# A change to a kernel

A Trainium2 kernel in raw Bass. Each change is traced through the code before it is run; then its result is given, and at the end why.

## The inputs

From the reference program:

~~~python
D_MODEL = 1024
BATCH = 1
SEQ = 512
DEPTH = 2
CHUNK = 128
RET_HEADS = 4
RET_QK_DIM = 128
RET_V_DIM = 256
RET_QK_WIDTH = RET_HEADS * RET_QK_DIM
RET_V_WIDTH = RET_HEADS * RET_V_DIM
GMLP_GROUPS = 4
GMLP_WIDTH = D_MODEL
GMLP_GROUP_DIM = GMLP_WIDTH // GMLP_GROUPS
POOL_WINDOWS = (2, 4, 8, 16)
POOL_GROUPS = 4
POOL_WIDTH = D_MODEL
POOL_GROUP_DIM = POOL_WIDTH // POOL_GROUPS
N_BRANCH = 3
BRANCH_WIDTH = D_MODEL
D_FF = 4 * D_MODEL
N_MOD = 6
ROPE_BASE = 10000.0
EPS = 1e-6
SPLITS = (RET_QK_WIDTH, RET_QK_WIDTH, RET_V_WIDTH, RET_V_WIDTH,
          GMLP_WIDTH, GMLP_WIDTH, POOL_WIDTH, N_BRANCH * D_MODEL)
D_IN = 2 * RET_QK_WIDTH + 2 * RET_V_WIDTH + 2 * GMLP_WIDTH + POOL_WIDTH + N_BRANCH * D_MODEL
N_A_LAYERS = DEPTH // 2
N_B_LAYERS = DEPTH - N_A_LAYERS
A_HEADS = 16
A_HEAD_DIM = D_MODEL // A_HEADS
A_QKV_WIDTH = 3 * A_HEADS * A_HEAD_DIM
Q_BLOCK = 128
B_GROUPS = ((128, 1), (512, 4), (2048, 16))
B_N_GROUPS = len(B_GROUPS)
B_HEADS_PER_GROUP = 8
def setup_inputs(seed=0):
    out = dict(first_inputs(seed))
    for name, value in second_inputs(seed + 1).items():
        if name != "x":
            out[name + "_2"] = value
    return out
def setup_inputs(seed=0):
    import zlib
    import numpy as np
    out = dict(_drawn_inputs(seed))
    spreads = {}
    factors = {'norm1': 4.821,
     'norm2': 3.449,
     'bs_gmlp': 2.72,
     'vnorm_gmlp': 8.0,
     'b_pool': 29.19,
     'kv_norm_g_2': 3.232,
     'ffn_conv_b_2': 2.869}
    for name, (base, spread) in spreads.items():
        noise = np.random.default_rng([zlib.crc32(name.encode()), seed]).standard_normal(out[name].shape)
        drawn = base * np.exp(spread * noise) if base else spread * noise
        out[name] = __import__('jax').numpy.asarray(drawn.astype(out[name].dtype))
    for name, factor in factors.items():
        out[name] = (out[name] * factor).astype(out[name].dtype)
    return out
~~~

## The kernel

This version passes the check below. Parts that the changes do not touch are left out, as marked.

~~~python
from contextlib import ExitStack, contextmanager
import numpy as np
import concourse.bass as bass
from concourse import mybir
F32 = mybir.dt.float32
F32R = mybir.dt.float32r
I32 = mybir.dt.int32
ACT = mybir.ActivationFunctionType
ALU = mybir.AluOpType
AX = mybir.AxisListType
P = 128
S = 512
D = 1024
KT = D // P
# ... lines 15 to 19 left out
SLABS = (8, 8, 6)
EPS = 1e-6
NEG = -1e30
RING = 4
# ... lines 24 to 29 stand in the diff
FIRST_MOD = (8, 0, None, 9, 10, 2, 11, 3, 12, 4, 13, 5, 14, 6, 15, 7)
FIRST_SHIFT = tuple(n for n, m in enumerate(FIRST_MOD) if m is None)
SHIFT_BANK = (3,)
POOL_RESTS = 7
LAYER_TILES = N_ADA + 8 * 8 + 3 * 16 + 4 + 8 * 7
LAYER_BANKS = LAYER_TILES - N_ADA + 4
FFN2_TILES = 2 * sum(SLABS) + 8 * len(SLABS)
TILES = LAYERS * LAYER_TILES + (16 + 8 + 8 + FFN2_TILES) + (12 + 12 + 12 + 4 + FFN2_TILES)
# ... lines 38 to 49 left out
class Count:
    def __init__(self, start=0):
        self.n, self.off = start, None
    def value(self, back=0):
        return self.n - back if self.off is None else self.off + (self.n - back)
    def next(self, k=1):
        self.n += k
        return self.value()
def span(i, n):
    return slice(i, i + n) if isinstance(i, int) else bass.ds(i, n)
def at(i):
    return slice(i, i + 1) if isinstance(i, int) else bass.ds(i, 1)
@contextmanager
def repeat(eng, trips, steps):
    saved = [(c, c.n, c.off, k) for c, k in steps.items()]
    with eng.Fori(0, trips) as i:
        for c, _, off, k in saved:
            c.off = i * k if off is None else off + i * k
        yield i
        for c, n, _, k in saved:
            assert c.n == n + k, f"a pass adds {c.n - n}, not {k}: {[x.n - m for x, m, _, _ in saved]}"
    for c, n, off, k in saved:
        c.n, c.off = n + k * trips, off
def build(nc, stream, first, xT, crow, pos, consts, decay, tables, ws, bs, vec2, wf, outT):
    with ExitStack() as ctx:
        def sb(name, shape, dt=F32):
            return ctx.enter_context(nc.sbuf_tensor(name, shape, dt))
        def sem(name):
            return ctx.enter_context(nc.semaphore(name))
        raw = sb("raw", [P, RING, TILE])
        hi = sb("hi", [P, RING, TILE], F32R)
        lo = sb("lo", [P, RING, TILE], F32R)
        x = sb("x", [P, KT, S])
        with nc.sbuf_tensor("hH", [P, KT, S], F32R) as hH, nc.sbuf_tensor("hL", [P, KT, S], F32R) as hL:
            pass
        hF = sb("hF", [P, 2 * KT * S])
        with nc.sbuf_tensor("yH", [P, KT, S], F32R) as yH, nc.sbuf_tensor("yL", [P, KT, S], F32R) as yL:
            pass
        yF = sb("yF", [P, 2 * KT * S])
        with nc.sbuf_tensor("halved", [P, 3 * KT, S], F32R) as halved:
            pass
        act3 = sb("act3", [P, 3 * KT, S])
        halfB, halfA, halfM = halved[:, KT:2 * KT], halved[:, 0:KT], halved[:, 2 * KT:3 * KT]
        A, B, M = act3[:, 0:KT], act3[:, KT:2 * KT], act3[:, 2 * KT:3 * KT]
        st = sb("st", [P, 4, S])
        with nc.sbuf_tensor("tabR", [P, 4, S], F32R) as tabR:
            pass
        tab = sb("tab", [P, 3072])
        with nc.sbuf_tensor("scrR", [P, 1280], F32R) as scrR:
# ... lines 99 to 103 left out
        mod = sb("mod", [P, N_ADA])
# ... lines 105 to 111 left out
        pb = ctx.enter_context(nc.psum_tensor("pb", [P, 8, S], F32))
# ... lines 113 to 152 left out
        def block_A(p, j):
            at = KT * S + p * S + j * P
# ... lines 155 to 158 left out
        def summed_A(p, hp):
            if p == A_HEADS // 2 - 1:
                return yF[:, (2 + hp) * S:(2 + hp) * S + S - P]
            at = (7 - p % 2 + KT * hp) * S
# ... lines 163 to 182 left out
        def bias_B(hp, half):
            if hp and not half:
                return scr[:, 2 * S:2 * S + 256]
            at = 1152 + 512 * hp + 256 * (half - hp)
# ... lines 187 to 189 left out
        def probs_B(u, hp):
            at = (2 * u + hp) % 4 * S + (P if u == 1 else 0)
            return (tab if u >= 2 else yF)[:, at:at + b_width(u)]
        def summed_B(p, hp):
            at = (4 + 2 * (p % 2) + hp) * S
            return yF[:, at:at + S]
        def out_B(p):
            at = 8 + 2 * (p % 2)
            return yF[:, at * S:(at + 1) * S], yF[:, (at + 1) * S:(at + 2) * S]
        OUTS = [(0, n, 2) for n in range(0, KT, 2)] + [(1, n, 2) for n in range(0, KT - 2, 2)] + [(1, KT - 2, 1), (1, KT - 1, 1)]
        HALF = (slice(0, S // 2), slice(S // 2, S))
        B_PAIRS, B_UNITS = 4, 16
        yBH, yBL = halved[:, 12:16], halved[:, 16:20]
# ... lines 203 to 205 left out
        def first_at(n):
            if n < 8:
                return yF[:, n * TILE:(n + 1) * TILE]
# ... lines 209 to 214 stand in the diff
        r_tok = stat[:, 8:12]
        mcol = sb("mcol", [P, 64])
        negc = sb("negc", [P, 64])
        landed = [sem(f"landed{s}") for s in range(RING)]
        first_in = [sem(f"first_in{n}") for n in range(N_FIRST)]
        shift_full = sem("shift_full")
        hi_ready = sem("hi_ready")
        lo_ready = sem("lo_ready")
        tile_done = sem("tile_done")
        half_full = sem("half_full")
        token_full = sem("token_full")
        bank_free = sem("bank_free")
# ... lines 227 to 260 left out
        rs_full = sem("rs_full")
        summed = sem("summed")
        rooted = sem("rooted")
        h_ready = sem("h_ready")
# ... lines 265 to 270 stand in the diff
        score_ready = sem("score_ready")
        o_full = sem("o_full")
        o_normed = sem("o_normed")
        half_ready = sem("half_ready")
# ... lines 275 to 326 left out
        product = sem("product")
# ... lines 328 to 340 left out
        def _(sp):
# ... lines 342 to 367 left out
            with repeat(sp, (TILES - early) // RING, {freed: RING}) as i:
                for s in range(RING):
                    sp.wait_ge(lo_ready, freed.next())
                    sp.dma_start(raw[:, s], stream[bass.ds(i * RING + (early + s), 1)].rearrange("a p c -> (a p) c")
                                 ).then_inc(landed[s], 16)
            for half, n, size in OUTS:
                c = HALF[half]
                sp.wait_ge(out_ready, KT * half + n + size)
                sp.dma_start(outT[:, n:n + size, c], act3[:, n:n + size, c]).then_inc(out_done, 16)
            sp.wait_ge(out_done, 16 * len(OUTS))
        @block.gpsimd
        def _(pool):
            banks, layers, vecs, sq, osq, osr, lr = Count(4), Count(), Count(), Count(), Count(), Count(), Count()
# ... lines 381 to 404 left out
            def sum_all(double=False, split=False):
# ... lines 406 to 412 left out
                if split:
                    pool.sem_inc(late_added, 1)
                    pool.wait_ge(late_rounded, lr.next())
# ... lines 416 to 421 stand in the diff
                    pool.wait_ge(hi_ready, k + 1)
                    pool.tensor_tensor(lo[:, k], raw[:, k], hi[:, k].bitcast(F32), ALU.subtract)
                    pool.drain().then_inc(lo_ready, 1)
                pool.wait_ge(h_full, k + 1)
                pool.tensor_tensor(hL[:, k], st[:, k % 4], hH[:, k].bitcast(F32), ALU.subtract)
                pool.drain().then_inc(h_pool, 1)
            pool.dma_start(v2[:], vec2).then_inc(vec_in, 16)
            for l in range(LAYERS):
# ... lines 430 to 434 left out
                pool.sem_inc(ws_seen, 1)
                pool.affine_select(out=wsT, in_=wsT, pattern=[[0, 4], [1, P]], compare_op=ALU.is_ge, fill=0.0,
                                   base=0, channel_multiplier=-1).then_inc(ws_ready, 1)
                for h in range(R_HEADS):
# ... lines 439 to 441 left out
                    pool.drain().then_inc(osq_added, 1)
                    pool.wait_ge(osq_rounded, osr.next())
                    pool.tensor_tensor(sqL(h), o[:, 0:S], sqH(h).bitcast(F32), ALU.subtract)
# ... lines 445 to 450 stand in the diff
                    sum_all(double=True)
                banks.next(LAYER_BANKS - 16)
            pool.wait_ge(layer_done, 1 + LAYERS)
# ... lines 454 to 456 left out
            for p in range(A_HEADS // 2):
                for n, (j, hp) in enumerate(A_BLOCKS):
# ... lines 459 to 472 left out
            pool.wait_ge(y_ready, 56 * LAYERS + 8)
# ... lines 474 to 478 left out
            pool.wait_ge(bank_free, banks.next(12))
# ... lines 480 to 493 left out
            for p in range(B_PAIRS):
                if p >= 2:
                    pool.wait_ge(b_total, p - 1)
                for u in (1, 2):
                    for hp in range(2):
                        pool.wait_ge(bT_exp, 2 * (4 * p + u) + hp + 1)
                        total = summed_B(p, hp)
                        if u == 1:
                            first, second = (yF[:, (2 * n + hp) * S:(2 * n + hp + 1) * S] for n in range(2))
                            pool.tensor_tensor(total, first, second, ALU.add)
                        else:
                            natural = total.rearrange("p (b r) -> p b r", r=4)
                            part = probs_B(u, hp).rearrange("p (r b) -> p b r", r=4)
# ... lines 507 to 516 left out
        def _(pe):
            tiles, banks = Count(4), Count()
            h_k, y_k, half_k = Count(), Count(), Count()
# ... lines 520 to 562 left out
            def tiles_T(n, aH, aL, ready, ks=KT, peel=False, ada=False, between={}):
                if peel:
                    first_T(aH, aL, ready, ks, between)
                    n -= RING
                    ready = None
                with repeat(pe, n // RING, {tiles: RING + 4 * ada, banks: RING}):
                    for s in range(RING):
                        tile_T(s, aH, aL, ks, ready if s == 0 else None, ada)
# ... lines 571 to 737 left out
            def last_tiles_halved(aH, aL):
                for s in (2, 3):
                    pe.wait_ge(lo_ready, tiles.next())
                    pe.wait_ge(bank_free, banks.next())
                    half_tile(s, s, aH, aL, HALF[0]).then_inc(half_full, 1)
                half_tile(2, 6, aH, aL, HALF[1], {3: lambda: half_sums(0)}).then_inc(tile_done, 1)
                half_spread(0)
                half_tile(3, 7, aH, aL, HALF[1]).then_inc(tile_done, 1)
# ... lines 746 to 753 left out
            def final_tiles(aH, aL, ks):
                for s in (1, 2, 3):
                    pe.wait_ge(lo_ready, tiles.next())
                    pe.wait_ge(bank_free, banks.next())
                    half_tile(s, s, aH, aL, HALF[0], ks=ks).then_inc(half_full, 1)
                pe.wait_ge(bank_free, banks.value(-1))
                half_tile(1, 0, aH, aL, HALF[1], {3: lambda: final_mean(0)}, ks).then_inc(tile_done, 1)
                half_tile(2, 6, aH, aL, HALF[1], ks=ks).then_inc(tile_done, 1)
                half_tile(3, 7, aH, aL, HALF[1], ks=ks).then_inc(tile_done, 1)
            def first_tiles_halved(h0):
                for half, c in enumerate(HALF):
                    for k in range(KT):
# ... lines 766 to 769 left out
                        w = slice(k * P, (k + 1) * P)
                        pe.wait_ge(h_rounded, rounded.next())
                        for s in range(3):
                            if half == k == 0:
                                pe.wait_ge(lo_ready, tiles.next())
                                pe.wait_ge(bank_free, banks.next())
                            pe.matmul(pb[:, s, c], hi[:, s, w], hH[:, k, c], start=k == 0, stop=False)
                            pe.matmul(pb[:, s, c], lo[:, s, w], hH[:, k, c], start=False, stop=False)
                        pe.wait_ge(h_ready, h0 + KT * half + k + 1)
                        for s in range(3):
                            ins = pe.matmul(pb[:, s, c], hi[:, s, w], hL[:, k, c], start=False, stop=k == KT - 1)
# ... lines 781 to 786 stand in the diff
                                    start=first and t == 0, stop=last and t == TT - 1)
                return ins
            def late_sums():
                pe.wait_ge(sq_sum, ss.next())
# ... lines 791 to 822 left out
            for l in range(LAYERS):
# ... lines 824 to 834 left out
                def scores(h):
                    pe.wait_ge(rope_ready, rope.value() + 8)
                    for j in range(TT):
                        if j == 0 and h:
                            pe.wait_ge(score_ready, sc.value() + 4 * h)
                        if j == 3:
                            pe.wait_ge(score_ready, sc.value() + 4 * h + 1)
# ... lines 842 to 865 left out
                pe.wait_ge(bank_free, banks.value(-4))
# ... lines 867 to 874 left out
                pe.wait_ge(o_normed, on.value() + 2)
                tile_T(0, hH, hL, between={1: lambda: square_sum(2)})
                square_sum(3)
                pe.wait_ge(o_normed, on.value() + 4)
# ... lines 879 to 904 left out
                for g in range(4):
                    pe.wait_ge(lo_ready, tiles.next())
                    pe.wait_ge(bank_free, banks.next(2))
                    pe.wait_ge(half_ready, half_k.next(2))
                    for e in range(2):
                        for k in range(2):
                            w = slice(k * 256 + e * P, k * 256 + (e + 1) * P)
                            ins = three(pb[:, (2 * g + e) % 4], hi[:, g, w], lo[:, g, w],
                                        halfB[:, 2 * g + k], halfA[:, 2 * g + k], k == 0, k == 1)
                    ins.then_inc(tile_done, 1)
                gated_pairs(ada=True)
                y_k.next(8)
                m0 = half_k.value()
# ... lines 918 to 920 left out
                    tile_T(s, halfB, halfM)
                last_tiles_halved(halfB, halfM)
                h0 = h_k.value()
# ... lines 924 to 933 stand in the diff
                    last_tiles_halved(yH, yL)
                else:
                    tiles_T(8, yH, yL, (y_ready, y_k.value()))
                y_k.next(8)
            def conv_ffn(mean_at, last=False):
                h0 = h_k.value()
                h_k.next(8)
                for j, n in enumerate(SLABS):
                    if j == 0:
                        tiles_T(2 * n, yH, yL, (h_ready, h0), peel=True, between={mean_at: late_mean})
                    else:
                        tiles_T(2 * n, yH, yL, None)
                    if last and j == len(SLABS) - 1:
                        first_T(midH, midL, (y_ready, y_k.value()), n)
# ... lines 948 to 1130 left out
            def scores_B(U):
                p, u = U // 4, U % 4
                g, w, at = max(0, u - 1), b_width(u), b_bank(U)
# ... lines 1134 to 1231 left out
        def _(act):
            split, done, stf = Count(), Count(4), Count()
            land = [Count() for _ in range(RING)]
# ... lines 1235 to 1237 left out
            def tick(s, static=None, ada=False):
                s = (s + AHEAD) % RING
                if static is not None and static + AHEAD >= TILES:
                    return
                at_land = land[s].next(16)
                if ada:
                    return
                act.wait_ge(landed[s], at_land)
                act.wait_ge(tile_done, split.next())
                act.activation(hi[:, s], raw[:, s], ACT.Copy).then_inc(hi_ready, 1)
# ... lines 1248 to 1254 left out
            def to_st(s, scale=1.0, bias=0.0, func=ACT.Identity, bank=None):
                act.wait_ge(st_free, stf.next())
                b = s if bank is None else bank
                act.activation(st[:, s:s + 1], pb[:, b:b + 1], func, bias=bias, scale=scale).then_inc(bank_free, 1)
            def tiles_T(n, drain, uses_st=True, last=False, peel=False, ada=False, x_steps={}):
                def body(i, first=False):
                    for s in range(RING):
                        t = None if not last else TILES - RING * (n // RING - i) + s
                        if ada:
                            for j in ADA_TICKS[s]:
                                tick(j, ada=j < RING)
                        elif s or not first:
                            tick(s, t)
                        act.wait_ge(tile_done, done.next())
                        drain(i, s)
                if peel:
                    body(0, True)
                    bodies(n // RING - 1, {**({stf: RING} if uses_st else {}), **x_steps}, lambda i: body(i + 1))
                    return
                bodies(n // RING, {**({stf: RING} if uses_st else {}), **x_steps, **(dict(ada_ring) if ada else {})},
                       body, last)
            tok = Count()
            def token_wait(t):
                if t < TT - 1:
                    act.wait_ge(token_full, tok.next())
                else:
                    act.wait_ge(tile_done, done.next(RING))
# ... lines 1282 to 1290 left out
            def square(k):
                act.activation(act3[:, at(k)], x[:, at(k)], ACT.Square).then_inc(squared, 1)
# ... lines 1293 to 1296 left out
            def to_x_halved(shift, peel=False):
                def square_of(k, c):
                    act.wait_ge(x_added, xa.next())
                    act.activation(A[:, k, c], x[:, k, c], ACT.Square).then_inc(squared, 1)
                def rounded(half, k):
                    c = HALF[half]
                    act.wait_ge(h_scaled, hs.next())
                    act.activation(hH[:, k, c], st[:, k % 4, c], ACT.Identity, bias=shift[:, k:k + 1]).then_inc(h_rounded, 1)
# ... lines 1305 to 1327 left out
                done.next(KT)
            def to_late(dst, gain, double=False, second=None):
                def work(k):
                    act.wait_ge(x_added, xa.next())
                    act.activation(dst[:, k], x[:, k], ACT.Identity, bias=0.0, scale=gain[:, k:k + 1]).then_inc(h_rounded, 1)
                    square(k)
                    if double:
                        act.activation(B[:, k], x[:, k], ACT.Square, scale=v2[:, W_FIN1 + k:W_FIN1 + k + 1]).then_inc(squared, 1)
                    if second is not None:
# ... lines 1337 to 1342 stand in the diff
                act.wait_ge(late_added, la.next())
                act.activation(sumH, A[:, 0], ACT.Copy).then_inc(late_rounded, 1)
                act.wait_ge(summed, sums.next())
                act.activation(rows, pb[:, 5], ACT.Abs_reciprocal_sqrt, bias=epsc, scale=-2.0)
                act.drain()
                act.activation(root_sq, rows, ACT.Square).then_inc(rooted, 1)
            def late_tiles(work, func=ACT.Sqrt):
                act.activation(cs[:, 2, 0:1], epsc, func)
                tick(0)
                for n in range(KT):
                    done.next()
# ... lines 1354 to 1357 left out
            def late_rows(double=False):
# ... lines 1359 to 1364 left out
                act.activation(rows, pb[:, 5], ACT.Copy).then_inc(r_copied, 1)
# ... lines 1366 to 1384 left out
            act.activation(first_rows, first_root, ACT.Square).then_inc(rooted, 1)
            def first_hi(s):
                split.next()
                act.wait_ge(landed[s], land[s].next(16))
                act.activation(hi[:, s], raw[:, s], ACT.Copy).then_inc(hi_ready, 1)
# ... lines 1390 to 1408 left out
                def drain(i, s):
                    to_st(s, func=ACT.Identity if s % 2 else ACT.Sigmoid)
                tiles_T(16, drain, ada=ada)
            of, means, oa = Count(1), Count(), Count()
            for l in range(LAYERS):
                def drain_to(first, func):
                    def drain(i, s):
                        act.activation(act3[:, at(i * RING + s + first), :], pb[:, s:s + 1], func
                                       ).then_inc(bank_free, 1)
                    return drain
                def drain_tok(first, func):
                    def drain(i, t):
                        act.activation(act3[:, bass.ds(i + first + 2 * t, 1), :], pb[:, t:t + 1], func
                                       ).then_inc(bank_free, 1)
                    return drain
                tiles_T(8, lambda i, s: None, uses_st=False, peel=True)
                tiles_N(2, drain_tok(8, ACT.Copy))
# ... lines 1426 to 1432 left out
                def root_of(h):
# ... lines 1434 to 1438 left out
                    act.activation(rr_head(h), r_head(h), ACT.Square).then_inc(rooted, 1)
                def rounded_sum(h):
                    act.wait_ge(osq_added, oa.next())
                    act.activation(sqH(h), Osq[h % 2][:, 0:S], ACT.Copy).then_inc(osq_rounded, 1)
# ... lines 1443 to 1466 left out
                tiles_T(8, drain_to(0, ACT.Gelu_apprx_tanh), uses_st=False, ada=True)
                for n in range(KT):
                    s = n % RING
                    tick(s)
                    act.wait_ge(tile_done, done.next())
                    act.wait_ge(y_ready, l * 56 + (8 + n + 1))
                    act.activation(A[:, n], pb[:, s], ACT.Copy).then_inc(bank_free, 1)
                pairs()
                for g in range(4):
                    tick(g)
                    act.wait_ge(tile_done, done.next())
                    for e in range(2):
                        n = 2 * g + e
                        to_st(n % 4, scale=v1[:, span(l * V_ALL + (V_PS + n), 1)], bias=bpps[:, n:n + 1])
                pairs(True)
# ... lines 1482 to 1490 stand in the diff
                    act.wait_ge(gain_ready, 1)
                    late_tiles(to_late(hH, gain2, double=True))
            cv, us, pr = Count(), Count(), Count()
            def conv_ffn(layer):
                wide_rows()
                first = 0
                for j, n in enumerate(SLABS):
                    def gate(m):
# ... lines 1499 to 1503 left out
                    for i in range(2 * n):
# ... lines 1505 to 1514 left out
                        act.activation(A[:, s], st[:, s], ACT.Identity, scale=w, bias=b).then_inc(c_ready, 1)
                        if i % 2 == 0 and m:
                            act.wait_ge(product, pr.next())
                            act.activation(midH[:, m - 1], A[:, 2 * (m - 1) % RING], ACT.Copy).then_inc(product_hi, 1)
# ... lines 1519 to 1524 left out
            def split_hi(first):
                for n in range(8):
# ... lines 1527 to 1531 left out
                    act.activation(halved[:, first + n], st[:, s], ACT.Copy).then_inc(qk_hi, 1)
            split_hi(0)
            act.wait_ge(f_full, 1)
            act.activation(zT[0:32], pb[0:32, 4], ACT.Copy).then_inc(zT_ready, 1)
# ... lines 1536 to 1679 left out
        def _(dve):
            split, drained = Count(), Count(4)
            land = [Count() for _ in range(RING)]
            lands = lambda n: {c: 16 * n for c in land}
            done = Count(4)
# ... lines 1685 to 1697 left out
            def tick(s, static=None, ada=None, width=TILE):
                s = (s + AHEAD) % RING
                if static is not None and static + AHEAD >= TILES:
                    return
                at_land = land[s].next(16)
                if ada is not None:
                    dve.wait_ge(landed[s], at_land)
                    ada_sum(s, ada)
                    return
                dve.wait_ge(hi_ready, split.next())
                dve.tensor_tensor(lo[:, s, 0:width], raw[:, s, 0:width], hi[:, s, 0:width].bitcast(F32), ALU.subtract
                                  ).then_inc(lo_ready, 1)
# ... lines 1710 to 1720 left out
            def tiles_T(n, work, last=False, peel=False, ada=None, from_bank=False):
                def body(i, first=False):
                    for s in range(RING):
                        t = None if not last else TILES - RING * (n // RING - i) + s
                        if ada is not None:
                            for j in ADA_TICKS[s]:
                                if j >= RING or not first:
                                    tick(j, ada=four[:, j:j + 1] if j < RING else None)
                            if s == 1:
                                take(i, ada)
                        elif s or not first:
                            tick(s, t)
                        done.next()
                        if work is None:
                            drained.next()
                        elif from_bank:
                            drained.next()
                            dve.wait_ge(tile_done, done.value())
                            work(i, s)
                        else:
                            dve.wait_ge(bank_free, drained.next())
                            work(i, s)
                if peel:
                    body(0, True)
                    bodies(n // RING - 1, lambda i: body(i + 1), steps={**ring, **lands(2)} if ada is not None else None)
                    return
                bodies(n // RING, body, last, {**ring, **lands(2)} if ada is not None else None)
# ... lines 1748 to 1824 left out
            def add_halved(gate, gain, shift, peel=False):
# ... lines 1826 to 1828 left out
                def rstd_of(half):
                    a, b = 2 * half, 2 * half + 2
                    newton(pb[:, 4, a:b], stat[:, 8 + a:8 + b], stat[:, 12 + a:12 + b], stat[:, 4 + a:4 + b], 1.0 / D)
                    dve.sem_inc(rs_ready, 1)
# ... lines 1833 to 1836 left out
                def rest(half, k):
                    c = HALF[half]
                    dve.wait_ge(h_rounded, hr.next())
                    dve.scalar_tensor_tensor(hL[:, k, c], st[:, k % 4, c], shift[:, k:k + 1], hH[:, k, c].bitcast(F32),
                                             ALU.add, ALU.subtract).then_inc(h_ready, 1)
                for n in range(KT - 2):
                    if n or not peel:
                        tick(n % RING)
                    dve.wait_ge(tile_done, done.next())
                    add(n, n % RING, slice(0, S)).then_inc(bank_free, 1)
# ... lines 1847 to 1853 left out
                dve.wait_ge(tile_done, done.next())
# ... lines 1855 to 1860 left out
                for k in range(KT):
                    if k == 2:
                        dve.wait_ge(tile_done, done.next())
# ... lines 1864 to 1879 left out
                drained.next(KT)
            def add_to_x(n, last=False, gate=None, final=False, peel=False):
                def add(i, s):
                    k = at(i * RING + s)
                    if gate is None:
                        dve.tensor_tensor(x[:, k], pb[:, s:s + 1], x[:, k], ALU.add).then_inc(bank_free, 1)
                    else:
                        dve.scalar_tensor_tensor(x[:, k], pb[:, s:s + 1], mod[:, at(i * RING + s + gate)], x[:, k],
                                                 ALU.mult, ALU.add).then_inc(bank_free, 1)
                    ins = dve.drain()
# ... lines 1890 to 1895 stand in the diff
            pi2 = 2 * np.pi
            c1 = 6.28125
            c2 = float(np.float32(round((pi2 - c1) * 2 ** 21) / 2 ** 21))
            c3 = float(np.float32(pi2 - c1 - c2))
# ... lines 1900 to 2007 left out
            for l in range(LAYERS):
# ... lines 2009 to 2094 left out
                for n in range(KT):
# ... lines 2096 to 2105 left out
                    drained.next()
# ... lines 2107 to 2125 left out
                for i in range(4):
                    for s in range(RING):
                        tick(s, width=S if i == 3 and s else TILE)
                        done.next()
                        dve.wait_ge(bank_free, drained.next())
# ... lines 2131 to 2133 left out
                for g in range(4):
                    tick(g, width=TILE if g else S)
                    done.next()
                    for e in range(2):
                        n = 2 * g + e
                        dve.wait_ge(bank_free, drained.next())
                        halves(st[:, n % 4], yH[:, n], yL[:, n])
                        dve.sem_inc(st_free, 1)
                def last_branch(i, s):
                    if s % 2:
# ... lines 2144 to 2150 left out
                        dve.tensor_tensor(halfM[:, n], b, halfB[:, n].bitcast(F32), ALU.subtract)
                        dve.drain().then_inc(half_ready, 1)
                        dve.sem_inc(st_free, 2)
                tiles_T(16, last_branch, ada=0)
                tick(0)
                geff_of(l, V_N2, 32)
                add_halved(16, geff, mod[:, 24:32], peel=True)
                def hidden(i, s):
                        n = at(i * RING + s)
                        u = st[:, s:s + 1]
                        dve.scalar_tensor_tensor(u, u, 0.0, u, ALU.max, ALU.mult)
                        dve.drain()
# ... lines 2163 to 2171 stand in the diff
                    dve.sem_inc(layer_done, 1)
                else:
                    dve.wait_ge(vec_in, 16)
                    dve.tensor_tensor(gain2[:], v2[:, W_FIN1:W_FIN1 + 8], v2[:, W_MIX:W_MIX + 8], ALU.mult)
                    dve.drain().then_inc(gain_ready, 1)
                    late_tiles(lambda k: late_rest(k, hH, hL, gain2), gate=40)
                    dve.sem_inc(layer_done, 1)
            gt, cr, ph = Count(), Count(), Count()
            def conv_ffn(layer):
# ... lines 2181 to 2185 left out
                first = 0
                for j, n in enumerate(SLABS):
# ... lines 2188 to 2193 left out
                    for i in range(2 * n):
                        s, m = i % RING, i // 2
                        drained.next()
                        dve.wait_ge(tile_done, done.next())
                        dve.tensor_tensor(st[:, s], pb[:, s], rows, ALU.mult).then_inc(bank_free, 1)
# ... lines 2199 to 2201 left out
                        if i % 2 == 0 and m:
                            multiplied(m - 1)
                            dve.drain().then_inc(product, 1)
                        if i % 2 and m:
# ... lines 2206 to 2208 left out
                            dve.drain().then_inc(y_ready, 1)
# ... lines 2210 to 2503 left out
def kernel(**inputs):
# ... lines 2505 to 2509 left out
    for l in range(LAYERS):
        w = a["w_in"][l]
        q, k, v, g, u, vs, p, gates = np.split(w, np.cumsum([512, 512, 1024, 1024, 1024, 1024, 1024]), axis=1)
        gate = [tiles_t(gates[:, D * n:D * (n + 1)]) for n in range(3)]
# ... lines 2514 to 2523 left out
    def conv_ffn(l):
        up, down, at = tiles_t(a["ffn_w_up_2"][l]), a["ffn_w_down_2"][l], 0
# ... lines 2526 to 2536 left out
    first = np.stack([next(late) if m is None else ada[0][m] for m in FIRST_MOD])
# ... lines 2538 to 2546 left out
    data = {
        "stream": stream, "first": first,
        "xT": np.ascontiguousarray(a["x"][0].T.reshape(KT, P, S).transpose(1, 0, 2)),
        "crow": np.ascontiguousarray(a["c"][0].reshape(1, D)),
        "pos": np.ascontiguousarray(np.broadcast_to(a["positions"], (P, S))),
        "consts": c, "decay": decay, "tables": tables,
# ... lines 2553 to 2563 left out
~~~

## The check

Each version is built for the chip and then run in the instruction-level simulator with its race detector on. The run must end, and the outputs must be finite and agree with the reference within bounds. A version can fail by a data race, a semaphore race, a deadlock, NaN or inf, wrong values, a read of memory that it has not written, or a refusal by the build. The simulator fills memory that was never written with NaN and refuses most reads of bytes that still belong to an earlier tile.

## Change 1, to the kernel above

~~~diff
--- before.py
+++ after.py
@@ -24,6 +24,7 @@
 ADA_TICKS = ((0, 1), (2, 3, 4), (5, 6), (7,))
 AHEAD = RING - 1
 TILE = KT * P
+FAST_SLABS, FAST_GROUPS = (1, 2, 3), 4
 N_ADA = 6 * D // P
 N_FIRST = 16
 FIRST_ON_PE = (1,)
@@ -209,6 +210,16 @@
             return act3[:, KT + 2 * (n - 8):KT + 2 * (n - 8) + 2].rearrange("p a s -> p (a s)")
         wfHL = scrR[:, 2 * S:2 * S + KT * 32].rearrange("p (k n) -> p k n", k=KT)
         midH, midL = halved[:, KT:2 * KT], halved[:, 2 * KT:3 * KT]
+        quarters = lambda a: a.rearrange("p a (b c) -> p (a b) c", b=2)
+        KH, TH = (slice(0, 4), slice(4, KT)), (slice(0, S // 2), slice(S // 2, S))
+        t_raw = [None] + [quarters(act3[:, 10 + 2 * n:12 + 2 * n]) for n in range(1, 5)]
+        t_part = [quarters(act3[:, 20 + 2 * n:22 + 2 * n]) for n in range(2)]
+        tokH = [None, hH[:, KH[0], TH[1]]] + [quarters(halved[:, 4 * n - 8:4 * n - 6]) for n in range(2, 5)]
+        tokL = [None, hL[:, KH[0], TH[1]]] + [quarters(halved[:, 4 * n - 6:4 * n - 4]) for n in range(2, 5)]
+        e_at = lambda q, i=None: slice(12 + 6 * q, 15 + 6 * q) if i is None else 12 + 6 * q + i - 2
+        eH_at = lambda q, i=None: slice(15 + 6 * q, 18 + 6 * q) if i is None else 15 + 6 * q + i - 2
+        kept = lambda q, i: st[:].rearrange("p a s -> p (a s)")[:, (4 * q + i) * 256:(4 * q + i + 1) * 256]
+        fast_at = lambda l, j, g: (l * len(FAST_SLABS) + j - 1) * FAST_GROUPS + g
         gain2 = sb("gain2", [P, 8])
         stat2 = sb("stat2", [P, 16])
         r_first, r_resid = stat2[:, 0:4], stat2[:, 8:12]
@@ -265,6 +276,18 @@
         h_scaled = sem("h_scaled")
         h_rounded = sem("h_rounded")
         x_added = sem("x_added")
+        t_sums = sem("t_sums")
+        t_hi = sem("t_hi")
+        t_lo = sem("t_lo")
+        s1_ready = sem("s1_ready")
+        w_sums = sem("w_sums")
+        e_hi = sem("e_hi")
+        e_lo = sem("e_lo")
+        e_free = sem("e_free")
+        p_full = sem("p_full")
+        p_kept = sem("p_kept")
+        d_ready = sem("d_ready")
+        hidden_hi = sem("hidden_hi")
         y_ready = sem("y_ready")
         rope_ready = sem("rope_ready")
         score_full = sem("score_full")
@@ -416,6 +439,42 @@
                     pool.tensor_tensor(sumL, A[:, 0], sumH.bitcast(F32), ALU.subtract)
                     pool.drain()
                 pool.sem_inc(sq_sum, 1)
+            def token_sums(l):
+                pool.wait_ge(h_ready, KT - POOL_RESTS + 16 * (2 * l + 1))
+                b = lambda n, k, t: (hH, hL)[n][:, KH[k], TH[t]].bitcast(F32)
+                pool.tensor_tensor(t_raw[1], b(0, 0, 1), b(0, 0, 0), ALU.subtract)
+                pool.tensor_tensor(t_raw[3], b(0, 1, 1), b(0, 0, 1), ALU.subtract)
+                pool.tensor_tensor(t_part[0], b(1, 0, 1), b(1, 0, 0), ALU.subtract)
+                pool.tensor_tensor(t_part[1], b(1, 1, 1), b(1, 0, 1), ALU.subtract)
+                pool.drain()
+                pool.tensor_tensor(t_raw[1], t_raw[1], t_part[0], ALU.add)
+                pool.tensor_tensor(t_raw[3], t_raw[3], t_part[1], ALU.add)
+                pool.drain()
+                pool.tensor_tensor(t_raw[2], b(0, 1, 1), t_raw[1], ALU.subtract)
+                pool.drain()
+                pool.tensor_tensor(t_raw[2], t_raw[2], b(1, 1, 1), ALU.add)
+                pool.drain()
+                pool.tensor_tensor(t_raw[4], b(0, 1, 0), t_raw[2], ALU.subtract)
+                pool.drain()
+                pool.tensor_tensor(t_raw[4], t_raw[4], b(1, 1, 0), ALU.add)
+                pool.drain().then_inc(t_sums, 1)
+            def weight_sums(l, j, g):
+                n, q = (l + 1) * LAYER_TILES - 64 + 16 * j + 2 * g, g % 2
+                s0, s1 = 2 * q, 2 * q + 1
+                a11, a12, a21, a22 = raw[:, s0, 0:S], raw[:, s0, S:2 * S], raw[:, s1, 0:S], raw[:, s1, S:2 * S]
+                e2, e3, e4 = (act3[:, e_at(q, i)] for i in (2, 3, 4))
+                pool.wait_ge(landed[s0], 16 * (n // RING + 1))
+                pool.wait_ge(landed[s1], 16 * (n // RING + 1))
+                if fast_at(l, j, g) >= 2:
+                    pool.wait_ge(e_free, fast_at(l, j, g) - 1)
+                pool.tensor_tensor(e3, a11, a21, ALU.subtract)
+                pool.drain()
+                pool.tensor_tensor(a21, a21, a22, ALU.add)
+                pool.drain().then_inc(s1_ready, 1)
+                pool.tensor_tensor(e2, a21, a11, ALU.subtract)
+                pool.drain()
+                pool.tensor_tensor(e4, a12, e2, ALU.subtract)
+                pool.drain().then_inc(w_sums, 1)
             sq.next(KT)
             for k in range(POOL_RESTS):
                 if k < RING:
@@ -445,6 +504,11 @@
                     pool.drain().then_inc(osq_split, 1)
                 banks.next(16)
                 sum_squares()
+                token_sums(l)
+                pool.wait_ge(t_lo, l + 1)
+                for j in FAST_SLABS:
+                    for g in range(FAST_GROUPS):
+                        weight_sums(l, j, g)
                 if l < LAYERS - 1:
                     sum_squares()
                 else:
@@ -781,6 +845,40 @@
                             if half and k == KT - 1:
                                 ins.then_inc(tile_done, 1)
                 tile_T(3, hH, hL)
+            def fast_group(l, j, g):
+                at, q = fast_at(l, j, g), g % 2
+                s0, s1, d0 = 2 * q, 2 * q + 1, 4 + 2 * q
+                one_sum, other_sum = pb[:, s0, 0:256], pb[:, s1, 0:256]
+                quarter = lambda k, t: (hH[:, KH[k], TH[t]], hL[:, KH[k], TH[t]])
+                ring_part = lambda s, k: [w[:, s, k * S:(k + 1) * S] for w in (hi, lo)]
+                extra = lambda i: (halved[:, eH_at(q, i)], halved[:, e_at(q, i)])
+                def product(out, weights, tokens, first=True):
+                    (wH, wL), (aH, aL) = weights, tokens
+                    for k in range(4):
+                        w = slice(k * P, (k + 1) * P)
+                        for n, (wP, aP) in enumerate(((wH, aH), (wH, aL), (wL, aH))):
+                            ins = pe.matmul(out, wP[:, w], aP[:, k], start=first and k == n == 0, stop=k == 3 and n == 2,
+                                            skip_group_check=not first)
+                    return ins
+                pe.wait_ge(lo_ready, tiles.next())
+                pe.wait_ge(bank_free, banks.next(2))
+                product(one_sum, ring_part(s0, 0), quarter(0, 0)).then_inc(p_full, 1)
+                pe.wait_ge(lo_ready, tiles.next())
+                if j == 1 and g == 0:
+                    pe.wait_ge(t_lo, l + 1)
+                product(other_sum, ring_part(s1, 0), (tokH[1], tokL[1])).then_inc(p_full, 1)
+                if g >= 2:
+                    pe.wait_ge(y_ready, y_k.value() + 2 * (g - 1))
+                product(pb[:, d0, 0:256], ring_part(s0, 1), quarter(1, 0)).then_inc(tile_done, 1)
+                product(pb[:, d0 + 1, 0:256], ring_part(s1, 1), (tokH[4], tokL[4])).then_inc(tile_done, 1)
+                pe.wait_ge(e_lo, at + 1)
+                pe.wait_ge(p_kept, 3 * at + 1)
+                product(one_sum, extra(2), (tokH[2], tokL[2]), False).then_inc(p_full, 1)
+                pe.wait_ge(p_kept, 3 * at + 2)
+                product(other_sum, extra(4), quarter(1, 1), False).then_inc(p_full, 1)
+                pe.wait_ge(p_kept, 3 * at + 3)
+                product(one_sum, extra(3), (tokH[3], tokL[3]), False).then_inc(p_full, 1)
+                pe.sem_inc(e_free, 1)
             def column_of(n, a, first, last):
                 for t in range(TT):
                     ins = pe.matmul(pb[:, 4, 4 * n + t:4 * n + t + 1], a[:, t * P:(t + 1) * P], ones[:, 0:1],
@@ -924,10 +1022,11 @@
                 h_k.next(16)
                 first_tiles_halved(h0)
                 tiles_T(4, hH, hL, None)
-                with repeat(pe, 3, {tiles: 16, banks: 16, y_k: 8}):
+                for j in FAST_SLABS:
                     tiles_T(8, yH, yL, (y_ready, y_k.value()))
                     y_k.next(8)
-                    tiles_T(8, hH, hL, None)
+                    for g in range(FAST_GROUPS):
+                        fast_group(l, j, g)
                 if l < LAYERS - 1:
                     for n in range(6):
                         tile_T(n % RING, yH, yL, ready=None if n else (y_ready, y_k.value()))
@@ -1337,6 +1436,65 @@
                         act.activation(yH[:, k], x[:, k], ACT.Identity, bias=0.0, scale=second[:, k:k + 1]
                                        ).then_inc(kv_rounded, 1)
                 return work
+            def token_hi(l):
+                act.wait_ge(t_sums, l + 1)
+                for n in (1, 2, 3, 4):
+                    act.activation(tokH[n], t_raw[n], ACT.Copy)
+                act.drain().then_inc(t_hi, 1)
+            def fast_hi(l, j, g, part):
+                at, q = fast_at(l, j, g), g % 2
+                if part == 2:
+                    act.wait_ge(w_sums, at + 1)
+                    act.activation(halved[:, eH_at(q)], act3[:, e_at(q)], ACT.Copy).then_inc(e_hi, 1)
+                    return
+                s = 2 * q + part
+                act.wait_ge(landed[s], land[s].next(16))
+                if part:
+                    act.wait_ge(s1_ready, at + 1)
+                act.wait_ge(tile_done, split.next())
+                act.activation(hi[:, s], raw[:, s], ACT.Copy).then_inc(hi_ready, 1)
+            def down_slab(l, j):
+                for n in range(KT):
+                    if n < 5:
+                        tick(n % RING)
+                    elif n == 6:
+                        for part in range(3):
+                            fast_hi(l, j, 0, part)
+                    act.wait_ge(tile_done, done.next())
+            def fast_slab(l, j):
+                def keep(g, i, bank):
+                    at, q = fast_at(l, j, g), g % 2
+                    act.wait_ge(p_full, 5 * at + i + 1)
+                    act.activation(kept(q, i), pb[:, bank, 0:256], ACT.Copy).then_inc(p_kept, 1)
+                def hidden_out(g, e):
+                    d = pb[:, 4 + 2 * (g % 2) + e]
+                    act.wait_ge(d_ready, 2 * fast_at(l, j, g) + e + 1)
+                    act.activation(d, d, ACT.Relu)
+                    act.drain()
+                    act.activation(d, d, ACT.Square)
+                    act.drain()
+                    act.activation(yH[:, 2 * g + e], d, ACT.Copy).then_inc(hidden_hi, 1)
+                for g in range(FAST_GROUPS):
+                    s0, s1 = 2 * (g % 2), 2 * (g % 2) + 1
+                    if g:
+                        hidden_out(g - 1, 0)
+                        hidden_out(g - 1, 1)
+                    keep(g, 0, s0)
+                    if g + 1 < FAST_GROUPS:
+                        fast_hi(l, j, g + 1, 0)
+                    else:
+                        tick(1)
+                    keep(g, 1, s1)
+                    if g + 1 < FAST_GROUPS:
+                        fast_hi(l, j, g + 1, 1)
+                        fast_hi(l, j, g + 1, 2)
+                    else:
+                        tick(2)
+                    keep(g, 2, s0)
+                    done.next(2)
+                hidden_out(FAST_GROUPS - 1, 0)
+                hidden_out(FAST_GROUPS - 1, 1)
+                tick(3)
             la = Count()
             def wide_rows():
                 tick(0)
@@ -1482,9 +1640,10 @@
                 tick(0)
                 to_x_halved(mod[:, 24:32], peel=True)
                 tiles_T(8, lambda i, s: to_st(s), peel=True)
-                with repeat(act, 3, {split: 16, done: 16, stf: 8, **{c: 64 for c in land}}):
-                    tiles_T(8, lambda i, s: None, uses_st=False)
-                    tiles_T(8, lambda i, s: to_st(s))
+                token_hi(l)
+                for j in FAST_SLABS:
+                    down_slab(l, j)
+                    fast_slab(l, j)
                 if l < LAYERS - 1:
                     to_x_halved(mod[:, 0:8])
                 else:
@@ -1890,6 +2049,68 @@
                     if final:
                         ins.then_inc(x_added, 1)
                 tiles_T(n, add, last=last, peel=peel, from_bank=True)
+            def token_lo(l):
+                dve.wait_ge(t_hi, l + 1)
+                for n in (1, 2, 3, 4):
+                    ins = dve.tensor_tensor(tokL[n], t_raw[n], tokH[n].bitcast(F32), ALU.subtract)
+                ins.then_inc(t_lo, 1)
+            def fast_lo(l, j, g):
+                at, q = fast_at(l, j, g), g % 2
+                for s in (2 * q, 2 * q + 1):
+                    land[s].next(16)
+                    dve.wait_ge(hi_ready, split.next())
+                    if s == 2 * q:
+                        dve.wait_ge(w_sums, at + 1)
+                    dve.tensor_tensor(lo[:, s], raw[:, s], hi[:, s].bitcast(F32), ALU.subtract).then_inc(lo_ready, 1)
+                dve.wait_ge(e_hi, at + 1)
+                dve.tensor_tensor(halved[:, e_at(q)], act3[:, e_at(q)], halved[:, eH_at(q)].bitcast(F32), ALU.subtract
+                                  ).then_inc(e_lo, 1)
+            def down_slab(l, j):
+                for n in range(KT):
+                    if n < 5:
+                        tick(n % RING)
+                    elif n == 6:
+                        fast_lo(l, j, 0)
+                    drained.next()
+                    dve.wait_ge(tile_done, done.next())
+                    dve.scalar_tensor_tensor(x[:, n], pb[:, n % RING], mod[:, 40 + n:41 + n], x[:, n], ALU.mult, ALU.add
+                                             ).then_inc(bank_free, 1)
+            def fast_slab(l, j):
+                def hidden_rest(g, e):
+                    n = 2 * g + e
+                    dve.wait_ge(hidden_hi, 2 * fast_at(l, j, g) + e + 1)
+                    dve.tensor_tensor(yL[:, n], pb[:, 4 + 2 * (g % 2) + e], yH[:, n].bitcast(F32), ALU.subtract
+                                      ).then_inc(y_ready, 1)
+                for g in range(FAST_GROUPS):
+                    at, q = fast_at(l, j, g), g % 2
+                    one_sum, other_sum = pb[:, 2 * q, 0:256], pb[:, 2 * q + 1, 0:256]
+                    d0, d1 = pb[:, 4 + 2 * q], pb[:, 5 + 2 * q]
+                    if g:
+                        hidden_rest(g - 1, 0)
+                        hidden_rest(g - 1, 1)
+                    dve.wait_ge(p_kept, 3 * at + 1)
+                    dve.wait_ge(tile_done, done.next())
+                    dve.tensor_tensor(d0[:, TH[0]], d0[:, TH[0]], kept(q, 0), ALU.add)
+                    dve.wait_ge(tile_done, done.next())
+                    dve.tensor_copy(kept(q, 3), d1[:, TH[0]])
+                    if g + 1 < FAST_GROUPS:
+                        fast_lo(l, j, g + 1)
+                    else:
+                        tick(1)
+                        tick(2)
+                    dve.wait_ge(p_kept, 3 * at + 3)
+                    dve.wait_ge(p_full, 5 * at + 4)
+                    dve.tensor_tensor(d0[:, TH[1]], other_sum, kept(q, 2), ALU.add)
+                    dve.drain().then_inc(d_ready, 1)
+                    dve.wait_ge(p_full, 5 * at + 5)
+                    dve.tensor_tensor(d1[:, TH[0]], one_sum, kept(q, 3), ALU.add)
+                    dve.tensor_tensor(d1[:, TH[1]], one_sum, kept(q, 1), ALU.add)
+                    drained.next(2)
+                    dve.drain().then_inc(d_ready, 1)
+                    dve.sem_inc(bank_free, 2)
+                hidden_rest(FAST_GROUPS - 1, 0)
+                hidden_rest(FAST_GROUPS - 1, 1)
+                tick(3)
             dve.sem_inc(mix_free, 2)
             dve.wait_ge(pos_in, 16)
             dve.wait_ge(setup_in, 16)
@@ -2163,9 +2384,10 @@
                         halves(u, yH[:, n], yL[:, n])
                         dve.sem_inc(st_free, 1)
                 tiles_T(8, hidden, peel=True)
-                with repeat(dve, 3, {split: 16, drained: 16, done: 16, **lands(4)}):
-                    add_to_x(8, gate=40)
-                    tiles_T(8, hidden)
+                token_lo(l)
+                for j in FAST_SLABS:
+                    down_slab(l, j)
+                    fast_slab(l, j)
                 if l < LAYERS - 1:
                     first_vectors(l + 1)
                     add_halved(40, geff, mod[:, 0:8])
~~~

### Trace

1. Hunks in order.
- Constants: `FAST_SLABS` (1,2,3), `FAST_GROUPS` 4.
- Views: `t_raw[1..4]` = act3 rows 12:14, 14:16, 16:18, 18:20; `t_part` = rows 20:22, 22:24. `tokH[1]`/`tokL[1]` are the `KH[0], TH[1]` quarter of hH/hL; `tokH[2..4]` = halved 0:2, 4:6, 8:10, `tokL` 2:4, 6:8, 10:12. `e_at` rows 12:15 (q=0), 18:21 (q=1); `eH_at` 15:18, 21:24. `kept` = 256-wide pieces of `st`.
- Twelve new semaphores.
- Pool: `token_sums`, `weight_sums`, which rewrites `raw[:, s1, 0:S]`.
- PE: `fast_group` replaces the up tiles; banks s0, s1, d0, d0+1.
- ACT: `token_hi`, `fast_hi`, `down_slab`, `fast_slab`.
- DVE: `token_lo`, `fast_lo`, `down_slab`, `fast_slab`.

2. Ring index. LAYER_TILES = 48+64+48+4+56 = 220, a multiple of 4. The MLP is the last 64 tiles: up0 at 0..7, down at 8..15, up1 at 16. `16*j + 2*g` is right and n%4 = 2q = s0. For l=0, j=1, g=0: n=172, wait `landed` 16*44. Whether the `early` tiles and first ada tiles count on `landed` this way is left out.

3. Algebra. With b11..b22 indexed (k, t): t1=b12-b11, t3=b22-b12, t2=b22-t1, t4=b21-t2; s1=a21+a22, e2=s1-a11, e3=a11-a21, e4=a12-e2.
- d0 first half = a12 b21 + a11 b11 = c11.
- P1+e2 t2 is kept(2); other_sum = s1 t1 + e4 b22. At b12 alone (t1=b12, t2=-b12): s1 - e2 = a11. At b22: e2+e4 = a12. c12 is right.
- one_sum final = P1+e2 t2+e3 t3. c22 = that + s1 t1. At b12: -e2-e3+s1 = a21, right.
- c21 = one_sum + a22 t4. At b11 (t2=b11, t4=-b11): a11+e2-a22 = a21. At b22 (t2=t3=b22, t4=-b22): e2+e3-a22 = 0. At b12: -e2-e3+a22... = -(s1-a21)+a22 = 0. Right.

4. `tokH[1]` overwrites b12 in hH. Are earlier readers done? Pool's reads precede `t_sums`, which `token_hi` waits for. PE reads hH in `first_tiles_halved` and `tiles_T(4, hH, hL)`. ACT reaches `token_hi` after `act.wait_ge(tile_done, done.next())` for the eighth tile. DVE's write to hL follows `t_hi`. b12 is not read afterwards. Closed.

5. act3 reuse. `t_raw` rows 12..20 overlap `e_at`; `pool.wait_ge(t_lo, l + 1)` orders DVE's last read first. halved and act3 alias, as the closed `halved` block before `act3` shows. `tokH[2..4]` occupy rows 0..12, where A holds squares; `sum_squares()` precedes `token_sums`, which drains before `t_sums`. PE's last reads of halfB/halfM (rows 8..24) come before the x adds, which precede `h_ready`. The lines where PE reads A's sums are left out; h depends on those sums.

6. In-place `e`. DVE writes `halved[:, e_at(q)]` over `act3[:, e_at(q)]`, the same bytes, after `e_hi`, which ACT raises on completing its read. Pool rewrites e at group at after `e_free >= at-1`, i.e. group at-2 done on PE. `pe.sem_inc(e_free, 1)` is a bare sequencer increment after the last product. The Trainium skill, PSUM — Partial Sum Buffer, says an increment on a trailing sequencer instruction waits only for dispatch and can fire while the matmul is in flight. So does another chain order `extra(3)` reads of group at-2 against pool's write of e3?

7. The other waits of `weight_sums`: `landed[s0]` and `landed[s1]` for tile n. For g >= 2, SP issues these after `lo_ready` of tile n-4 (group at-2), raised by `fast_lo(at-2)`, which runs during group at-3 and before PE group at-2 even starts. For g=2: pool waits landed (after fast_lo(g=0)) and `e_free >= at-1`, nothing else. Its first instruction, `pool.tensor_tensor(e3, a11, a21, ALU.subtract)`, writes row 13 (q=0). PE's last product of g=0, `product(one_sum, extra(3), ...)`, reads `halved[:, e_at(0, 3)]` = row 13 as wL in the matmul k=3, n=2, the instruction directly before `sem_inc`. Completion of that product is signalled on `p_full`, which pool never waits for. Nothing orders the stationary read of row 13 with pool's write: a race, first at at=2 (l=0, j=1, g=2). In the passing code bare `sem_inc` calls shown follow a drain or a wait; none is printed on PE.

8. Could anything block earlier? First group: ACT `down_slab` ticks n=0..4 prepare down tiles 3..7. At n=6 `fast_hi` part 0 waits `tile_done` split, the tile four back (down 4); part 1 needs down 5; both are reachable. `s1_ready` needs landed up tiles, which SP issues after `lo_ready` of down 4, 5 (ticks n=1,2). DVE `fast_lo` at n=6 waits on those only, having freed banks through tile 5. No cycle.

9. Group g=0. PE `banks.next(2)` waits for the second-later bank count, covering banks 0, 1; bank_free per slab totals 8+8 on both sides. ACT keep(0,0), then `fast_hi(1,0)` needs tile_done of down 6, `fast_hi(1,1)` down 7. keep(0,2) needs `p_full` 3, which needs `e_lo` 1 and `p_kept` 1, available. At g=1, `fast_hi(2,0)` waits the first `tile_done` of group 0, raised after slot 0's last read (product 3); slot 1 likewise by product 4. `w_sums` for g=2 needs `e_free` 1, given. No deadlock.

10. PSUM bank conflicts. ACT keep(0) reads bank s0 before product 5 (`p_kept 3at+1`); keep(2) before product 7. DVE reads `other_sum` after `p_full 5at+4`, while PE writes s0. DVE adds to d0 after its `tile_done`; ACT touches d0 after `d_ready`. d1 copy precedes the write with a drain between. Banks 4..7 are rewritten at g>=2 after `y_ready + 2(g-1)`, which is hidden_rest(g-2, 1); for g<2 the down tiles waited on earlier `y_ready`, the exact form being left out.

11. Accumulation flags. Product 5 without start adds onto bank s0, whose bits product 1 set; no start touches that bank in between. Correct.

12. `kept`. ACT writes kept(q,0) at group at after `p_full`, itself behind `bank_free` from DVE's drained group at-2. First use against earlier `st` readers: DVE's `hidden` precedes its down adds, which free banks. yH rewrite follows `d_ready`, after the down tiles. DVE `x[:, n]` adds lose their drain, but same-row reuse comes only after the `dve.drain()` calls of `fast_slab`.

13. Ring source. DVE reads `raw` after `w_sums`, so SP's refill follows pool's reads and its a21 write. ACT part 0 only reads s0. Closed.

14. Weighing. Values, counts and banks hold. The write of e3 in group 2 depends only on a sequencer increment that does not mark matmul completion, and it comes in layer 0 before any output. The forecast is a data race between PE's `extra(3)` read and pool's e3 write.

Verdict before the run: it fails with a data race (chance of passing: 25 in 100).

### Result

The version read memory that it had not written, or went out of bounds.

~~~text
RuntimeError: Attempt to read data for sbuf tensor halved (id: 16) accessed memory that's potentially conflicting with
  - act3 (line 77, 
~~~

## Trying a fix

Step 7 found it. The read through `halved` is likely PE's `extra(3)` weight in row 13, which Pool's `e3` write has handed to `act3` (declared at line 77) after the early `e_free`. Pool needs PE's completion; `p_full` already carries it. The message is cut after `line 77,`.

~~~diff
--- before.py
+++ after.py
@@ -284,5 +284,4 @@
         e_hi = sem("e_hi")
         e_lo = sem("e_lo")
-        e_free = sem("e_free")
         p_full = sem("p_full")
         p_kept = sem("p_kept")
@@ -467,5 +466,5 @@
                 pool.wait_ge(landed[s1], 16 * (n // RING + 1))
                 if fast_at(l, j, g) >= 2:
-                    pool.wait_ge(e_free, fast_at(l, j, g) - 1)
+                    pool.wait_ge(p_full, 5 * (fast_at(l, j, g) - 1))
                 pool.tensor_tensor(e3, a11, a21, ALU.subtract)
                 pool.drain()
@@ -879,5 +878,4 @@
                 pe.wait_ge(p_kept, 3 * at + 3)
                 product(one_sum, extra(3), (tokH[3], tokL[3]), False).then_inc(p_full, 1)
-                pe.sem_inc(e_free, 1)
             def column_of(n, a, first, last):
                 for t in range(TT):
~~~

Each group raises `p_full` five times, the last on completion of `extra(3)`, so group at-2 ends at 5*(at-1). Pool's rewrite, and ACT's behind `w_sums`, then follow PE's reads. Later increments come from PE after the counted ones, and PE's group at-2 never waits for group at, so neither a semaphore race nor a cycle arises. The remaining risk is a second fault hidden behind this one, in left-out counts or the single increment of `token_lo`. Chance of passing: 73 in 100.

The patched version passed the check.

The pass bears the cause out: with Pool waiting for `p_full`, the refused read is gone and no second fault shows. The printed part of the message names neither the reading engine nor the row; the patched version was not run on a chip. The patch cures the fault and gives up only the early write of group at over group at-2's last reads. It leaves the change intact. In the cause, "declared at line 77" is loose: line 77 is the `nc.sbuf_tensor` call inside `sb`.

## Why change 1 failed

The deciding rule is from the Trainium skill, PSUM — Partial Sum Buffer: semaphore operations are sequencer-only and wait for dispatch of earlier instructions, not completion. Before the change Pool rewrote no weights here; ACT refilled `hi` only after `tile_done`, which the printed lines attach to a matmul.

By the PSUM page a chip is exposed too: full-size `e3` values could replace the low halves (not run).

The trace in hindsight. Steps 6 and 7 found the cause; step 14 chose the wrong class: "The forecast is a data race between PE's `extra(3)` read and pool's e3 write." It did not ask which of the simulator's reports would come first. Step 6 had already noted that `halved[:, e_at(q)]` and `act3[:, e_at(q)]` are "the same bytes", and the check's text says that most reads of bytes that still belong to an earlier tile are refused. No step played out write-then-read by tensor name.

Small corrections. Step 5 puts A over "rows 0..12"; A is rows 0:8, and rows 8:12 lie in B. Step 7's "before PE group at-2 even starts" holds for slot s0; slot s1's `lo_ready` is awaited before the second product. Its "during group at-3" is false for the case at hand: for g=2 the earlier `fast_lo(l, j, 0)` runs in `down_slab`. Its remark that the bare `sem_inc` calls shown follow a drain or a wait is not supported either: `dve.sem_inc(st_free, 1)` follows `halves(...)`, whose body is left out. The counts 220, 172, 44 and row 13 stand.

To carry over. When a buffer that an engine reads is released by a bare `sem_inc`, check that a completion signal still orders the last read before the next write, such as an increment attached to the reading instruction or to a drain after it. If the next writer uses another tensor name over the same bytes, play out write-then-read: it can be reported as a read of another tile's bytes instead of a race.
